# A change to a kernel

A Trainium2 kernel in Tile. Each change is traced through the code before it is run; then its result is given, and at the end why.

## The inputs

From the reference program:

~~~python
D_MODEL = 1024
BATCH = 1
SEQ = 256
DEPTH = 1
PLE_DIM = 256
MIX_WIDTH = D_MODEL
HG_WIDTH = D_MODEL // 2
HG_HEADS = 4
HG_DK = HG_WIDTH // HG_HEADS
HG_DV = HG_WIDTH // HG_HEADS
HG_CHUNK = 64
SB_WIDTH = MIX_WIDTH - HG_WIDTH
SB_HEADS = 8
SB_DH = SB_WIDTH // SB_HEADS
SB_BLOCK = 128
D_FF = -(-8 * D_MODEL // (3 * 256)) * 256
IN_COLS = 4 * HG_WIDTH + 3 * SB_WIDTH
EPS = 1e-6
D_MIX = D_MODEL
D_LRU = D_MIX // 2
LRU_HEADS = 8
LRU_HEAD_DIM = D_LRU // LRU_HEADS
CONV_WIDTH = 4
LRU_C = 8.0
D_GLA = D_MIX - D_LRU
GLA_HEADS = 4
GLA_DV = D_GLA // GLA_HEADS
GLA_DK = GLA_DV // 2
GLA_GATE_RANK = 16
GLA_GATE_NORM = 16.0
GLA_CHUNK = 64
N_GROUPS = 4
EXPERTS_PER_GROUP = 8
N_EXPERTS = N_GROUPS * EXPERTS_PER_GROUP
TOP_K = 2
D_EXPERT = D_MODEL // 2
MOE_BLOCK = 256
D_IN_PROJ = 2 * D_LRU + 2 * GLA_HEADS * GLA_DK + 2 * D_GLA + GLA_GATE_RANK
_drawn_inputs = setup_inputs
def setup_inputs(seed=0):
    out = dict(first_inputs(seed))
    for name, value in second_inputs(seed + 1).items():
        if name != "x":
            out[name + "_2"] = value
    return out
def setup_inputs(seed=0):
    import zlib
    import numpy as np
    out = dict(_drawn_inputs(seed))
    spreads = {}
    factors = {'conv_b_2': 3.393,
     'lru_br_2': 23.312,
     'lru_bi_2': 7.56,
     'gla_ba_2': 8.0,
     'b_coarse_2': 28.581,
     'b_fine_2': 8.0}
    for name, (base, spread) in spreads.items():
        noise = np.random.default_rng([zlib.crc32(name.encode()), seed]).standard_normal(out[name].shape)
        drawn = base * np.exp(spread * noise) if base else spread * noise
        out[name] = __import__('jax').numpy.asarray(drawn.astype(out[name].dtype))
    for name, factor in factors.items():
        out[name] = (out[name] * factor).astype(out[name].dtype)
    return out
~~~

## The kernel

This version passes the check below. Parts that the changes do not touch are left out, as marked.

~~~python
from contextlib import ExitStack
import concourse.bass as bass
import concourse.tile as tile
from concourse import mybir
from concourse._compat import with_exitstack
F32 = mybir.dt.float32
F32R = mybir.dt.float32r
BF16 = mybir.dt.bfloat16
I32 = mybir.dt.int32
AF = mybir.ActivationFunctionType
ALU = mybir.AluOpType
AX = mybir.AxisListType
PSUM = bass.MemoryType.PSUM
SP = mybir.EngineType.SP
P = 128
EPS = 1e-6
NEG = -1e30
# ... lines 18 to 24 stand in the diff
    dbg = dbg or (lambda name, ap: None)
    V, S, G, T = nc.vector, nc.scalar, nc.gpsimd, nc.tensor
    def pool(stack, name, bufs=1, **kw):
        return stack.enter_context(tc.tile_pool(name=name, bufs=bufs, reuse_waits="tile", **kw))
    const = pool(ctx, "const")
    res = pool(ctx, "res", 2)
    small = pool(ctx, "small", 4)
    ps = pool(ctx, "ps", 8, space=PSUM)
    dram = ctx.enter_context(tc.tile_pool(name="dram", bufs=1, space=bass.MemoryType.DRAM))
# ... lines 34 to 40 stand in the diff
        return f"{s}_{uid[0]}"
    def pst():
        return ps.tile([P, 512], F32, tag="ps", name=nm("ps"))
    def fl(t):
        return t.rearrange("p a t -> p (a t)")
    def kview(w):
        return w.rearrange("(j p) c -> p j c", p=P)
    raw_p = pool(st1, "wraw", 4)
    spl_p = pool(st1, "wspl", 2)
    w_in, w_ada = kview(d["w_in"][0]), kview(d["w_ada_2"][0])
    w_o, w_gu = kview(d["w_out"][0]), kview(d["w_gate_up"][0])
# ... lines 52 to 69 left out
    for i, sl in enumerate(SLABS):
# ... lines 71 to 90 left out
    def split(hi, lo, src, lo_eng=None):
# ... lines 92 to 94 left out
        lo_eng.tensor_tensor(lo, src, hi.bitcast(F32), op=ALU.subtract)
    def advance(n_load, n_split):
        while st["loaded"] < min(n_load, len(plan)):
            key, src, shape, _ = plan[st["loaded"]]
# ... lines 99 to 102 left out
        while st["split"] < min(n_split, len(plan)):
            key, src, shape, two = plan[st["split"]]
            if two:
                hi = spl_p.tile([P] + shape, F32R, tag="whi", name=nm("whi"))
                lo = spl_p.tile([P] + shape, F32R, tag="wlo", name=nm("wlo"))
# ... lines 108 to 117 left out
    x0 = res.tile([P, 2, 1024], F32, tag="res", name="x0")
    xin = d["x"][0].rearrange("(a p) f -> p a f", p=P)
    for a in range(2):
        nc.sync.dma_start(x0[:, a, :], xin[:, a, :])
    def bcast_row(src, pl=None, eng=None, n=1024):
# ... lines 123 to 129 stand in the diff
    G.memset(ones, 1.0)
    G.affine_select(out=ident, in_=ones, compare_op=ALU.is_equal, fill=0.0, base=0,
                    pattern=[[-1, P]], channel_multiplier=1)
    sel4 = big.tile([P, 8, 32], F32, name="sel4", bufs=1)
# ... lines 134 to 136 left out
    vec = const.tile([64, P], F32, name="vec")
# ... lines 138 to 151 left out
    for name, src, n in vsrc:
        nc.sync.dma_start(vec[r0:r0 + n, :], src)
        vcols[name] = (r0, n)
        r0 += n
    col = const.tile([P, 64], F32, name="col")
    def vcol(name, i=0, n=1):
        a = vcols[name][0] + i
        return col[:, a:a + n]
    def rsqrt_cols(ss, n, inv):
        m = small.tile([P, n], F32, tag=f"rm{n}", name=nm("rm"))
# ... lines 162 to 175 stand in the diff
            self.c = c
            self.ss = small.tile([P, 2, c], F32, tag=f"ssq{c}", name=nm("ssq"))
        def add(self, a, i, src, junk):
            S.activation(junk, src, AF.Square, accum_out=self.ss[:, a, i:i + 1])
        def rsqrt(self, n):
            s2 = self.ss[:, :, 0]
            if self.c > 1:
# ... lines 183 to 204 stand in the diff
        T.matmul(o, l[1], r[0], start=False, stop=stop)
    def fm_half(o, w, u, m):
        for j in range(8):
# ... lines 208 to 225 left out
    def weave(main, fill, every=1, count=1):
        for i, _ in enumerate(main):
            if i % every == every - 1:
                for _ in range(count):
                    next(fill, None)
# ... lines 231 to 242 stand in the diff
    oT_lo = op_.tile([P, 8, 256], F32R, name="oT_lo")
    mix_stack = ExitStack()
    mp = pool(mix_stack, "mix")
    mp2 = pool(mix_stack, "mix2", 2)
    it_t = mp.tile([P, P], I32, name="it_t")
    G.iota(it_t, [[1, P]], base=0, channel_multiplier=0)
    it_s = mp.tile([P, P], I32, name="it_s")
    G.iota(it_s, [[0, P]], base=0, channel_multiplier=1)
    xor = mp.tile([P, P], I32, name="xor")
    V.tensor_tensor(xor, it_t, it_s, op=ALU.bitwise_xor)
    G.affine_select(out=xor, in_=xor, compare_op=ALU.is_gt, fill=0, base=0,
                    pattern=[[1, P]], channel_multiplier=-1)
# ... lines 255 to 258 left out
        V.tensor_scalar(lmask[h], xor, float(h), None, op0=ALU.is_ge)
# ... lines 260 to 264 left out
    G.affine_select(out=negm, in_=negm, compare_op=ALU.is_gt, fill=NEG, base=0,
                    pattern=[[-1, P]], channel_multiplier=1)
# ... lines 267 to 301 left out
        S.activation(fl(KR[g]), pf, AF.Sigmoid, scale=-1.0)
# ... lines 303 to 311 left out
        V.tensor_tensor(fl(q0[g]), sq, pq, op=ALU.mult)
        V.tensor_tensor(fl(QD[g]), fl(q0[g]), fl(f[g]), op=ALU.mult)
# ... lines 314 to 330 left out
        for dst, i in ((sv, SV), (vi, HI)):
# ... lines 332 to 406 left out
        pc = pst()
# ... lines 408 to 427 left out
    scale = 64 ** -0.5
    sb_at = {}
    def sb_scores():
        for hp in range(4):
# ... lines 432 to 443 left out
                be = mp2.tile([P, 384], F32, tag="be", name=nm("be"))
# ... lines 445 to 454 left out
            for r in range(2):
                pt = pst()
# ... lines 457 to 462 left out
    def sb_out():
        for g in range(2):
# ... lines 465 to 477 left out
            for m in range(2):
                i = 2 * g + m
                src = o2[:, m * 256:(m + 1) * 256]
# ... lines 481 to 519 left out
    def mod_row(n, pl=None):
        i = mod_names.index(n)
        return bcast_row(mod_d[0, 1024 * i:1024 * i + 1024], pl)
# ... lines 523 to 536 left out
    s4 = small.tile([P, 4], F32, tag="s4", name="s4", bufs=1)
    V.tensor_reduce(s4, ssq.rearrange("p w a g -> p (w a) g"), axis=AX.X, op=ALU.add)
    rs4 = rsqrt_cols(s4, 4, 1.0 / 512)
# ... lines 540 to 546 stand in the diff
    mixt = mop.tile([P, 2, 1024], F32, name="mixt")
    ssm = SumSq(4)
    for cb in range(4):
        w = take("out", 256 * cb)
        top, bot = pst(), pst()
        tm_pair(top, w, (oT_hi, oT_lo), range(0, 4))
        tm_pair(bot, w, (oT_hi, oT_lo), range(4, 8))
        cs_ = slice(256 * cb, 256 * cb + 256)
        for a in range(2):
            dst = mixt[:, a, cs_]
            S.activation(dst, top[:, 256 * a:256 * a + 256], AF.Copy, scale=rs4[:, a:a + 1])
            V.scalar_tensor_tensor(dst, bot[:, 256 * a:256 * a + 256], rs4[:, 2 + a:3 + a], dst,
                                   op0=ALU.mult, op1=ALU.add)
            junk = mop2.tile([P, 256], F32, tag="jk", name=nm("jk"))
            ssm.add(a, cb, dst, junk)
        G.tensor_tensor(mixt[:, :, cs_], mixt[:, :, cs_], w_post[:, cs_].unsqueeze(1).to_broadcast([P, 2, 256]),
                        op=ALU.mult)
    modB = modulation(MOD_B)
    next(modB)
    next(modB)
# ... lines 567 to 585 stand in the diff
    hid_hi = fp.tile([P, 22, 256], F32R, name="hid_hi")
    hid_lo = fp.tile([P, 22, 256], F32R, name="hid_lo")
    def gate_up(i):
        pg = pst()
        fm_pair(pg, take("gu", 256 * i), uT)
        pu = pst()
        fm_pair(pu, take("gu", 2816 + 256 * i), uT)
        sl = fp2.tile([P, 512], F32, tag="sl", name=nm("sl"))
        S.activation(sl, pg, AF.Silu)
        V.tensor_tensor(sl, sl, pu, op=ALU.mult)
        split(fl(hid_hi[:, 2 * i:2 * i + 2, :]), fl(hid_lo[:, 2 * i:2 * i + 2, :]), sl)
# ... lines 597 to 599 left out
    for i, n in enumerate(("lru_wr_2", "lru_wi_2")):
        G.memset(bd[i], 0.0)
        src = d[n][0].rearrange("(a two) i j -> two i a j", two=2)
# ... lines 603 to 616 left out
    gmask = c2.tile([P, P], I32, name="gmask")
    G.memset(gmask, 1)
    G.affine_select(out=gmask, in_=gmask, compare_op=ALU.is_ge, fill=0, base=0,
                    pattern=[[1, P]], channel_multiplier=-1)
# ... lines 621 to 624 left out
    S.activation(lm[:, 0:4], lm[:, 0:4], AF.Exp, scale=-1.0)
    S.activation(lm[:, 0:4], lm[:, 0:4], AF.Ln, bias=1.0)
    V.tensor_scalar(lm[:, 4:8], lam, -1.0, 0.0, op0=ALU.mult, op1=ALU.max)
# ... lines 628 to 658 stand in the diff
    p_sb = fp.tile([P, 2, 256], F32, name="p_sb")
    nc.sync.dma_start(p_sb, d["p"][0, 0].rearrange("(a p) f -> p a f", p=P))
    acc = [[pst() for n in range(2)] for a in range(2)]
# ... lines 662 to 671 left out
    for a in range(2):
        for n in range(2):
            junk = fp2.tile([P, 512], F32, tag="sl", name=nm("jk"))
            ssy.add(a, n, acc[a][n], junk)
    pT = [fp.tile([P, 2, 256], F32R, name=f"pT{i}") for i in range(2)]
    pt = pst()
# ... lines 678 to 681 left out
    V.tensor_tensor(fl(pT[1]), pt, fl(pT[0]).bitcast(F32), op=ALU.subtract)
    rs = ssy.rsqrt(1024)
    h2 = res.tile([P, 2, 1024], F32, tag="res", name="h2")
    for a in range(2):
        for n in range(2):
            cs_ = slice(512 * n, 512 * n + 512)
# ... lines 688 to 692 left out
    pp1 = pool(ple, "ple", side="right")
    pp2 = pool(ple, "ple2", 2, side="right")
    pps = pp1.tile([P, 2, 1024], F32, name="pps")
    for a in range(2):
        for n in range(2):
            po = pst()
            for k in range(2):
                mm3(po, (pT[0][:, k, a * P:(a + 1) * P], pT[1][:, k, a * P:(a + 1) * P]),
                    (wpp[0][:, k, 512 * n:512 * n + 512], wpp[1][:, k, 512 * n:512 * n + 512]),
                    k == 0, k == 1)
            S.copy(pps[:, a, 512 * n:512 * n + 512], po)
    drain(modulation(MOD_C))
    hT = transposed(h2)
# ... lines 706 to 713 stand in the diff
        po = pst()
        tm_pair(po, w, hT)
        sgm = pp2.tile([P, 2, 256], F32, tag="sgm", name=nm("sgm"))
        S.activation(fl(sgm), po, AF.Sigmoid)
        cs_ = slice(256 * cb, 256 * cb + 256)
        V.tensor_tensor(sgm, sgm, pps[:, :, cs_], op=ALU.mult)
# ... lines 720 to 736 stand in the diff
    def load_expert(i, e, k):
        j = wsrc[k].shape[1] // P
        nc.sync.dma_start(W[3 * (i % 3) + k], wsrc[k][e].rearrange("o (p j) f -> p (o j f)", j=j))
    def open_w(n):
        wp = pool(mo, nm("mw"), side="right")
        for i in range(len(W), len(W) + n):
            W.append(wp.tile([P, 4096], F32, name=f"mw{i}"))
            if i < 3 * N_STATIC:
                load_expert(i // 3, slice(i // 3, i // 3 + 1), i % 3)
    mts = ExitStack()
# ... lines 747 to 753 stand in the diff
    gp = pool(gla, "gla")
    pl = pst()
    for a in range(2):
        for j in range(8):
            mm3(pl[:, 16 * a:16 * a + 16], (uT[0][:, j, a * P:(a + 1) * P], uT[1][:, j, a * P:(a + 1) * P]),
                (wlh[:, j, :], wll[:, j, :]), j == 0, j == 7)
    glt = gp.tile([P, 32], F32, name="glt")
    V.tensor_copy(glt, pl[:, :32])
    pl = pst()
    for a in range(2):
        T.transpose(pl[0:16, a * P:(a + 1) * P], glt[:, 16 * a:16 * a + 16], ident)
# ... lines 765 to 777 left out
    S.activation(fl(la), fl(la), AF.Exp, scale=-1.0)
    S.activation(fl(la), fl(la), AF.Ln, bias=1.0)
    V.tensor_tensor(fl(mn), fl(mn), fl(la), op=ALU.subtract)
    bcum = la
    V.tensor_tensor_scan(fl(bcum), rst_gl, fl(mn), 0.0, op0=ALU.mult, op1=ALU.add)
# ... lines 783 to 788 left out
    S.activation(fl(eb), fl(bcum), AF.Exp, scale=1.0 / 16)
    S.activation(fl(enb), fl(bcum), AF.Exp, scale=-1.0 / 16)
    S.activation(fl(ebl), fl(ebl), AF.Exp, scale=1.0 / 16)
    eb4 = fl(eb).rearrange("p (c i) -> p c i", i=64)
    kneg, kdec = enb, ebl
    V.tensor_tensor(fl(kneg), pk, fl(enb), op=ALU.mult)
    V.tensor_tensor(fl(kdec), pk, fl(ebl), op=ALU.mult)
# ... lines 796 to 802 left out
    for g in range(2):
        px = pst()
# ... lines 805 to 815 left out
    def slabs2():
        for g in range(2):
            pv = pst()
# ... lines 819 to 823 left out
        for g in range(2):
# ... lines 825 to 829 left out
            for a in range(2):
                dst = sgo[:, a, 256 * g:256 * g + 256]
# ... lines 832 to 863 left out
    def lru_gate(w, dst, bn):
        for g in range(2):
            pr = pst()
# ... lines 867 to 870 left out
    def mixers2():
        yield
        pt = pst()
# ... lines 874 to 883 left out
        G.tensor_tensor(fl(ig), fl(ig), fl(xc), op=ALU.mult)
# ... lines 885 to 888 left out
        for c in range(3):
# ... lines 890 to 897 left out
            for r in range(2):
                rr, cr = slice(64 * r, 64 * r + 64), slice(r * P, (r + 1) * P)
# ... lines 900 to 905 left out
        G.tensor_tensor(fl(rg), fl(av), fl(av), op=ALU.mult)
        yield
        V.scalar_tensor_tensor(fl(tv_), fl(rg), 1.0, fl(tv_), op0=ALU.add, op1=ALU.mult)
# ... lines 909 to 911 left out
        for a in range(2):
            po = pst()
# ... lines 914 to 923 left out
            for hh in range(4):
                junk = gp.tile([P, P], F32, tag="junk", name=nm("junk"))
                S.activation(junk, po[:, hh * P:(hh + 1) * P], AF.Square,
                             accum_out=ss8[:, 4 * a + hh:4 * a + hh + 1])
            og_ps.append(po)
            yield
        G.tensor_tensor(fl(tv_), fl(tv_), fl(ig), op=ALU.mult)
        G.memset(av[:, :, 0:1], 0.0)
        V.tensor_tensor_scan(fl(ig), fl(av), fl(tv_), 0.0, op0=ALU.mult, op1=ALU.add)
# ... lines 933 to 945 left out
    for j in range(0, 4, 2):
        pt = pst()
        for k in range(2):
            for a in range(2):
                T.transpose(pt[:, k * 256 + a * P:k * 256 + (a + 1) * P],
                            sgo[:, a, (j + k) * P:(j + k + 1) * P], ident)
        hi_ = fl(mT_hi[:, 4 + j:6 + j, :])
        S.copy(hi_, pt)
        V.tensor_tensor(fl(mT_lo[:, 4 + j:6 + j, :]), pt, hi_.bitcast(F32), op=ALU.subtract)
# ... lines 955 to 957 left out
    gla.close()
    lru.close()
    advance(len(plan), 0)
    open_w(3)
    xs = ExitStack()
# ... lines 963 to 970 stand in the diff
        tm_pair(po, w, (mT_hi, mT_lo))
        cs_ = slice(256 * cb, 256 * cb + 256)
# ... lines 973 to 1205 stand in the diff
        S.activation(xg.rearrange("p j s -> p (j s)"), x3[:, a], AF.Square, accum_out=ssf)
        rs = rsqrt_cols(ssf, 1, 1.0 / 1024)
        V.scalar_tensor_tensor(x3[:, a], x3[:, a], rs, rowF, op0=ALU.mult, op1=ALU.mult)
        nc.sync.dma_start(out[0].rearrange("(a p) f -> p a f", p=P)[:, a, :], x3[:, a])
    mo.close()
_INS = [
    "x", "p", "attn_pre_norm", "w_in", "hg_lower_gamma", "hg_out_norm", "sb_out_norm", "w_out",
    "attn_post_norm", "ffn_pre_norm", "w_gate_up", "w_down", "ffn_post_norm", "ple_proj",
    "ple_gate", "c_2", "w_ada_2", "b_ada_2", "g_mix_2", "g_ffn_2", "g_final_2", "w_in_2",
    "conv_w_2", "conv_b_2", "lru_wr_2", "lru_br_2", "lru_wi_2", "lru_bi_2", "lru_lambda_2",
    "gla_wa2_2", "gla_ba_2", "gla_gnorm_2", "w_out_2", "w_coarse_2", "b_coarse_2", "w_fine_2",
# ... lines 1217 to 1234 left out
~~~

## The check

Each version is built for the chip and then run in the instruction-level simulator with its race detector on. The run must end, and the outputs must be finite and agree with the reference within bounds. A version can fail by a data race, a semaphore race, a deadlock, NaN or inf, wrong values, a read of memory that it has not written, or a refusal by the build. The simulator fills memory that was never written with NaN and refuses most reads of bytes that still belong to an earlier tile. Tile gives a tile its slot at its first write; tiles of one tag take their slots in the order in which the code first writes them, while other ready work may be reordered; a deadlock over slots is found when the kernel is built. The race detector takes semaphore waits and drains, with what follows from them, as order. Queue order serves between TensorE's matmuls and transposes, except in the row-tile case below; on another engine it does not order a compute instruction's write after an earlier compute instruction's read, whatever the distance. It also counts as data races, when nothing orders them, two engines on one PSUM bank and 32-partition quadrant, reads included; two matmuls from different row tiles of one tiling mode into one bank and quadrant; and two Pool instructions in which different Q7 cores both read or both write the same 16 partitions, the cores being counted from each operand's start partition. A wait on an engine's compute instruction covers its earlier compute instructions. Most reads of SBUF or PSUM bytes last written under another tensor's name are refused, padding included.

## Change 1, to the kernel above

~~~diff
--- before.py
+++ after.py
@@ -18,7 +18,7 @@
 N_EXP = 32
 MAXPOS = 40
 N_STATIC = 3
-MIN_PAIRS = 5
+MINPOS = 8
 @with_exitstack
 def blocks_kernel(ctx: ExitStack, tc: tile.TileContext, d, out, dbg=None):
     nc = tc.nc
@@ -34,7 +34,7 @@
     mod_d = dram.tile([1, 6144], F32, name="mod_d")
     st1 = ctx.enter_context(ExitStack())
     big = pool(st1, "big", 2)
-    rows = pool(st1, "rows", 3)
+    rows = pool(st1, "rows", 2)
     uid = [0]
     def nm(s):
         uid[0] += 1
@@ -123,7 +123,9 @@
         t = (pl or rows).tile([P, n], F32, tag="row" if pl is None else nm("rowt"), name=nm("row"))
         (eng or nc.sync).dma_start(t, src.partition_broadcast(P))
         return t
-    w_pre = bcast_row(d["attn_pre_norm"][0])
+    npre = const.tile([16, P], F32, name="npre")
+    for i, n in enumerate(("attn_pre_norm", "ffn_pre_norm")):
+        nc.sync.dma_start(npre[8 * i:8 * i + 8, :], d[n][0].rearrange("(a p) -> a p", p=P))
     advance(3, 0)
     ident = const.tile([P, P], F32, name="ident")
     ones = const.tile([P, P], F32, name="ones")
@@ -162,14 +164,20 @@
         V.tensor_scalar(m, ss, inv, EPS, op0=ALU.mult, op1=ALU.add)
         ti = small.tile([P, n], I32, tag=f"ri{n}", name=nm("ri"))
         V.tensor_scalar(ti, m.bitcast(I32), 1, None, op0=ALU.logical_shift_right)
+        mh = small.tile([P, n], F32, tag=f"rh{n}", name=nm("rh"))
+        V.tensor_scalar(mh, m, -0.5, None, op0=ALU.mult)
         y = small.tile([P, n], F32, tag=f"ry{n}", name=nm("ry"))
         V.tensor_scalar(y.bitcast(I32), ti, -1.0, float(0x5F3759DF), op0=ALU.mult, op1=ALU.add)
         t = small.tile([P, n], F32, tag=f"rt{n}", name=nm("rt"))
         for _ in range(3):
-            V.tensor_tensor(t, y, y, op=ALU.mult)
-            V.tensor_tensor(t, t, m, op=ALU.mult)
-            V.tensor_scalar(t, t, -0.5, 1.5, op0=ALU.mult, op1=ALU.add)
-            V.tensor_tensor(y, y, t, op=ALU.mult)
+            if n <= 2:
+                for i in range(n):
+                    c = slice(i, i + 1)
+                    V.scalar_tensor_tensor(t[:, c], y[:, c], mh[:, c], y[:, c], op0=ALU.mult, op1=ALU.mult)
+            else:
+                V.tensor_tensor(t, y, y, op=ALU.mult)
+                V.tensor_tensor(t, t, mh, op=ALU.mult)
+            V.scalar_tensor_tensor(y, t, 1.5, y, op0=ALU.add, op1=ALU.mult)
         return y
     class SumSq:
         def __init__(self, c):
@@ -183,22 +191,42 @@
                 s2 = small.tile([P, 2], F32, tag="ss2", name=nm("ss2"))
                 V.tensor_reduce(s2, self.ss, axis=AX.X, op=ALU.add)
             return rsqrt_cols(s2, 2, 1.0 / n)
-    def transposed(src):
+    def transposed(src, fac=None, off=None, pl=None):
         hi = big.tile([P, 8, 256], F32R, tag="uTh", name=nm("uTh"), bufs=1)
         lo = big.tile([P, 8, 256], F32R, tag="uTl", name=nm("uTl"), bufs=1)
-        for j in range(0, 8, 2):
-            pt = pst()
+        pts = [pst() for j in range(4)]
+        for a in range(2):
+            for j in range(8):
+                T.transpose(pts[j // 2][:, j % 2 * 256 + a * P:j % 2 * 256 + (a + 1) * P],
+                            src[:, a, j * P:(j + 1) * P], ident)
+        for j, pt in zip(range(0, 8, 2), pts):
+            if fac is None:
+                h = fl(hi[:, j:j + 2, :])
+                S.copy(h, pt)
+                V.tensor_tensor(fl(lo[:, j:j + 2, :]), pt, h.bitcast(F32), op=ALU.subtract)
+                continue
             for k in range(2):
-                for a in range(2):
-                    T.transpose(pt[:, k * 256 + a * P:k * 256 + (a + 1) * P],
-                                src[:, a, (j + k) * P:(j + k + 1) * P], ident)
-            h = fl(hi[:, j:j + 2, :])
-            S.copy(h, pt)
-            V.tensor_tensor(fl(lo[:, j:j + 2, :]), pt, h.bitcast(F32), op=ALU.subtract)
+                i, p_ = j + k, pt[:, k * 256:(k + 1) * 256]
+                if off is None:
+                    S.activation(hi[:, i, :], p_, AF.Copy, scale=fac[:, i:i + 1])
+                    V.scalar_tensor_tensor(lo[:, i, :], p_, fac[:, i:i + 1], hi[:, i, :].bitcast(F32),
+                                           op0=ALU.mult, op1=ALU.subtract)
+                else:
+                    S.activation(hi[:, i, :], p_, AF.Identity, scale=fac[:, i:i + 1], bias=off[:, i:i + 1])
+                    t = pl.tile([P, 256], F32, tag="aff", name=nm("aff"), bufs=2)
+                    V.tensor_scalar(t, p_, fac[:, i:i + 1], off[:, i:i + 1], op0=ALU.mult, op1=ALU.add)
+                    V.tensor_tensor(lo[:, i, :], t, hi[:, i, :].bitcast(F32), op=ALU.subtract)
         return hi, lo
+    def columns(rows_, name, pl=const):
+        n = rows_.shape[0]
+        pt = pst()
+        T.transpose(pt[:, :n], rows_, ident[:n, :n])
+        c = pl.tile([P, n], F32, name=name)
+        V.tensor_copy(c, pt[:, :n])
+        return c
     def scaled(u, src, rs):
-        V.tensor_scalar(u[:, 0, :], src[:, 0, :], rs[:, 0:1], None, op0=ALU.mult)
-        S.activation(u[:, 1, :], src[:, 1, :], AF.Copy, scale=rs[:, 1:2])
+        V.tensor_scalar(u[:, 0, :], src[:, 0, :], rs[0], None, op0=ALU.mult)
+        S.activation(u[:, 1, :], src[:, 1, :], AF.Copy, scale=rs[1])
     def mm3(o, l, r, start, stop):
         T.matmul(o, l[0], r[0], start=start, stop=False)
         T.matmul(o, l[0], r[1], start=False, stop=False)
@@ -231,12 +259,13 @@
     ssx = SumSq(1)
     with tc.tile_pool(name="n0", bufs=1, reuse_waits="tile") as n0:
         u = n0.tile([P, 2, 1024], F32, name="u0")
-        xw = n0.tile([P, 2, 1024], F32, name="xw0")
+        rs = []
         for a in range(2):
             ssx.add(a, 0, x0[:, a, :], u[:, a, :])
-            V.tensor_tensor(xw[:, a, :], x0[:, a, :], w_pre, op=ALU.mult)
-        scaled(u, xw, ssx.rsqrt(1024))
-        uT = transposed(u)
+            rs.append(rsqrt_cols(ssx.ss[:, a, :], 1, 1.0 / 1024))
+        npc = columns(npre, "npc")
+        scaled(u, x0, rs)
+        uT = transposed(u, npc[:, 0:8])
     o_stack = ExitStack()
     op_ = pool(o_stack, "op")
     oT_hi = op_.tile([P, 8, 256], F32R, name="oT_hi")
@@ -540,7 +569,6 @@
     dbg("oT", oT_hi.bitcast(F32))
     mix_stack.close()
     w_post = bcast_row(d["attn_post_norm"][0])
-    w_fpre = bcast_row(d["ffn_pre_norm"][0])
     mo = ExitStack()
     mop = pool(mo, "mo")
     mop2 = pool(mo, "mo2", 2)
@@ -567,19 +595,21 @@
     rs = ssm.rsqrt(1024)
     h1 = res.tile([P, 2, 1024], F32, tag="res", name="h1")
     ssh = SumSq(1)
-    hw = mop.tile([P, 2, 1024], F32, name="hw")
+    us = mop.tile([P, 2, 1024], F32, name="us")
+    rs2 = []
     for a in range(2):
         V.scalar_tensor_tensor(h1[:, a, :], mixt[:, a, :], rs[:, a:a + 1], x0[:, a, :],
                                op0=ALU.mult, op1=ALU.add)
         ssh.add(a, 0, h1[:, a, :], mixt[:, a, :])
-        (V if a else G).tensor_tensor(hw[:, a, :], h1[:, a, :], w_fpre, op=ALU.mult)
+        rs2.append(rsqrt_cols(ssh.ss[:, a, :], 1, 1.0 / 1024))
     drain(modB)
-    scaled(hw, hw, ssh.rsqrt(1024))
-    uT = transposed(hw)
+    scaled(us, h1, rs2)
+    uT = transposed(us, npc[:, 8:16])
     dbg("h1", h1)
     mo.close()
     o_stack.close()
     c2 = pool(st1, "c2")
+    late = pool(ctx, "late", side="right")
     ffn = ExitStack()
     fp = pool(ffn, "ffn")
     fp2 = pool(ffn, "ffn2", 2)
@@ -628,31 +658,29 @@
     V.tensor_tensor(lm[:, 0:4], lm[:, 0:4], lm[:, 4:8], op=ALU.add)
     V.tensor_scalar(lm[:, 4:8], lm[:, 0:4], 8.0, None, op0=ALU.mult)
     V.tensor_scalar(lm[:, 8:12], lm[:, 0:4], -8.0, None, op0=ALU.mult)
-    wr = const.tile([P, 8, 36], F32, name="wr")
+    wr = late.tile([P, 8, 40], F32, name="wr")
+    G.memset(wr[:, :, 4:8], 0.0)
     nc.sync.dma_start(wr[:, :, 0:4], kview(d["w_coarse_2"][0]))
-    nc.sync.dma_start(wr[:, :, 4:36], kview(d["w_fine_2"][0]))
-    br = const.tile([1, 36], F32, name="br")
+    nc.sync.dma_start(wr[:, :, 8:40], kview(d["w_fine_2"][0]))
+    br = late.tile([1, 40], F32, name="br")
+    G.memset(br, NEG)
     nc.sync.dma_start(br[:, 0:4], d["b_coarse_2"])
-    nc.sync.dma_start(br[:, 4:36], d["b_fine_2"])
-    sut = const.tile([P, P], F32, name="sut")
+    nc.sync.dma_start(br[:, 8:40], d["b_fine_2"])
+    sut = late.tile([P, P], F32, name="sut")
     G.affine_select(out=sut, in_=ones, compare_op=ALU.is_gt, fill=0.0, base=0,
                     pattern=[[1, P]], channel_multiplier=-1)
-    iot = const.tile([P, P], F32, name="iot")
+    iot = late.tile([P, P], F32, name="iot")
     G.iota(iot, [[1, P]], base=0, channel_multiplier=0, allow_small_or_imprecise_dtypes=True)
-    desc = const.tile([P, 36], F32, name="desc")
-    G.iota(desc[:, 0:32], [[-1, 32]], base=32, channel_multiplier=0, allow_small_or_imprecise_dtypes=True)
-    G.iota(desc[:, 32:36], [[-1, 4]], base=4, channel_multiplier=0, allow_small_or_imprecise_dtypes=True)
-    qx = const.tile([P, 4], F32, name="qx")
+    qx = late.tile([P, 4], F32, name="qx")
     for r in range(4):
         G.memset(qx[32 * r:32 * r + 32, 0:1], 64.0 * r)
         G.iota(qx[32 * r:32 * r + 32, 1:2], [[0, 1]], base=0, channel_multiplier=1,
                allow_small_or_imprecise_dtypes=True)
     G.memset(qx[0:N_STATIC, 0:1], -1.0)
-    evm = const.tile([P, P], F32, name="evm")
+    evm = late.tile([P, P], F32, name="evm")
     V.tensor_copy(evm, qx[:, 1:2].to_broadcast([P, P]))
-    NP = MAXPOS // 2
-    off = const.tile([P, NP], F32, name="off")
-    G.iota(off, [[P, NP]], base=0, channel_multiplier=0, allow_small_or_imprecise_dtypes=True)
+    off = late.tile([P, MAXPOS // 2], F32, name="off")
+    G.iota(off, [[P, MAXPOS // 2]], base=0, channel_multiplier=0, allow_small_or_imprecise_dtypes=True)
     for i in range(3, 11):
         gate_up(i)
     w_fpost = bcast_row(d["ffn_post_norm"][0])
@@ -706,8 +734,10 @@
     ffn.close()
     dbg("h2", h2)
     x2 = res.tile([P, 2, 1024], F32, tag="res", name="x2")
-    xA = pp1.tile([P, 2, 1024], F32, name="xA")
-    rowA, rowB = mod_row("A1"), mod_row("B1")
+    us = pp1.tile([P, 2, 1024], F32, name="us2")
+    ab = small.tile([16, P], F32, tag="ab", name="ab1", bufs=1)
+    nc.sync.dma_start(ab, mod_d[0, 0:2048].rearrange("(a p) -> a p", p=P))
+    ab1 = columns(ab, "ab1c", pp1)
     ss2 = SumSq(4)
     for cb in range(4):
         w = take("pg", 256 * cb)
@@ -720,17 +750,13 @@
         V.tensor_tensor(x2[:, :, cs_], sgm, h2[:, :, cs_], op=ALU.add)
         for a in range(2):
             ss2.add(a, cb, x2[:, a, cs_], sgm[:, a, :])
-        G.tensor_tensor(xA[:, :, cs_], x2[:, :, cs_], rowA[:, cs_].unsqueeze(1).to_broadcast([P, 2, 256]),
-                        op=ALU.mult)
     dbg("x2", x2)
     modD = modulation(MOD_D)
     next(modD)
     rs = ss2.rsqrt(1024)
-    for a in range(2):
-        V.scalar_tensor_tensor(xA[:, a, :], xA[:, a, :], rs[:, a:a + 1], rowB, op0=ALU.mult, op1=ALU.add)
+    scaled(us, x2, [rs[:, a:a + 1] for a in range(2)])
     drain(modD)
-    dbg("hin", xA)
-    uT = transposed(xA)
+    uT = transposed(us, ab1[:, 8:16], ab1[:, 0:8], pp2)
     ple.close()
     W, wsrc = [], [d["w_gate_2"][0], d["w_up_2"][0], d["w_down_2"][0]]
     mo = ExitStack()
@@ -747,7 +773,20 @@
     mtp = pool(mts, "mt")
     mT_hi = mtp.tile([P, 8, 256], F32R, name="mT_hi")
     mT_lo = mtp.tile([P, 8, 256], F32R, name="mT_lo")
-    rowG1, rowA2, rowB2 = mod_row("G1"), mod_row("A2"), mod_row("B2")
+    rowG1 = mod_row("G1")
+    ab = small.tile([16, P], F32, tag="ab", name="ab2", bufs=1)
+    nc.sync.dma_start(ab, mod_d[0, 3072:5120].rearrange("(a p) -> a p", p=P))
+    ab2 = columns(ab, "ab2c", mtp)
+    abp = late.tile([P, 2, 8], F32, name="abp")
+    nc.sync.dma_start(abp, mod_d[0, 3072:5120].rearrange("(r p j) -> p r j", r=2, j=8))
+    wA = mtp.tile([P, 8, 40], F32, name="wA")
+    V.tensor_tensor(wA, wr, ab2[:, 8:16].unsqueeze(2).to_broadcast([P, 8, 40]), op=ALU.mult)
+    cB = late.tile([P, 40], F32, name="cB")
+    pc = pst()
+    for j in range(8):
+        T.matmul(pc[:, :40], ab2[:, j:j + 1].to_broadcast([P, P]), wr[:, j, :], start=j == 0, stop=False)
+    T.matmul(pc[:, :40], ones[0:1, :], br, start=False, stop=True)
+    V.tensor_copy(cB, pc[:, :40])
     lru = ExitStack()
     lp = pool(lru, "lru")
     gla = ExitStack()
@@ -963,8 +1002,19 @@
     xsp = pool(xs, "xs")
     xsp2 = pool(xs, "xs2", 2)
     x3 = res.tile([P, 2, 1024], F32, tag="res", name="x3")
-    xA = xsp.tile([P, 2, 1024], F32, name="xA2")
     ss3 = SumSq(4)
+    plg = pst()
+    def logits(cb):
+        pt = pst()
+        for k in range(2):
+            j = 2 * cb + k
+            for a in range(2):
+                T.transpose(pt[:, k * 256 + a * P:k * 256 + (a + 1) * P], x3[:, a, j * P:(j + 1) * P], ident)
+        xT = xsp2.tile([P, 2, 256], F32, tag="xT", name=nm("xT"))
+        S.copy(fl(xT), pt)
+        for k in range(2):
+            j = 2 * cb + k
+            T.matmul(plg[:40, :256], wA[:, j, :], xT[:, k, :], start=j == 0, stop=j == 7)
     for cb in range(4):
         w = take("out2", 256 * cb)
         po = pst()
@@ -973,233 +1023,229 @@
         V.tensor_tensor(x3[:, :, cs_], po.rearrange("p (a c) -> p a c", a=2),
                         rowG1[:, cs_].unsqueeze(1).to_broadcast([P, 2, 256]), op=ALU.mult)
         V.tensor_tensor(x3[:, :, cs_], x3[:, :, cs_], x2[:, :, cs_], op=ALU.add)
+        if cb:
+            logits(cb - 1)
         for a in range(2):
             junk = xsp2.tile([P, 256], F32, tag="jk", name=nm("jk"))
             ss3.add(a, cb, x3[:, a, cs_], junk)
-        G.tensor_tensor(xA[:, :, cs_], x3[:, :, cs_], rowA2[:, cs_].unsqueeze(1).to_broadcast([P, 2, 256]),
-                        op=ALU.mult)
+    logits(3)
     dbg("x3", x3)
-    rs = ss3.rsqrt(1024)
-    h2m = res.tile([P, 2, 1024], F32, tag="res", name="h2m")
-    for a in range(2):
-        V.scalar_tensor_tensor(h2m[:, a, :], xA[:, a, :], rs[:, a:a + 1], rowB2, op0=ALU.mult, op1=ALU.add)
-    dbg("h2m", h2m)
+    rs3 = ss3.rsqrt(1024)
+    lT = xsp.tile([40, 256], F32, name="lT")
+    V.tensor_copy(lT, plg[:40, :256])
+    pl = pst()
+    for a in range(2):
+        T.transpose(pl[:, 40 * a:40 * a + 40], lT[:, a * P:(a + 1) * P], ident[:40, :40])
+    L = late.tile([P, 2, 40], F32, name="L")
+    for a in range(2):
+        V.scalar_tensor_tensor(L[:, a], pl[:, 40 * a:40 * a + 40], rs3[:, a:a + 1], cB, op0=ALU.mult, op1=ALU.add)
+    dbg("L", L)
     xs.close()
     mts.close()
     st1.close()
     open_w(9 - len(W))
     mp = pool(mo, "moe")
-    hhi = mp.tile([P, 2, 8, P], F32R, name="hhi")
-    hlo = mp.tile([P, 2, 8, P], F32R, name="hlo")
+    xp3 = res.tile([P, 2, 8, P], F32, tag="res", name="xp3")
+    for a in range(2):
+        S.copy(xp3[:, a], x3[:, a, :].rearrange("t (p j) -> t j p", j=8))
     rowG2 = mod_row("G2", mp)
+    rowF = bcast_row(d["g_final_2"], mp)
     rk = ExitStack()
-    rp = pool(rk, "router")
-    h2T = rp.tile([P, 8, 256], F32, name="h2T")
-    for j in range(0, 8, 2):
-        pt = pst()
+    rp = pool(rk, "router", side="right")
+    def top(src, n, name):
+        mx = rp.tile([P, 2, 8], F32, name=name + "m")
+        ix = rp.tile([P, 2, 8], mybir.dt.uint32, name=name + "i")
+        for a in range(2):
+            V.max(mx[:, a], src[:, a])
+        for a in range(2):
+            V.max_index(ix[:, a], mx[:, a], src[:, a])
+        fx = rp.tile([P, 2, n], F32, name=name + "f")
+        V.tensor_copy(fx, ix[:, :, 0:n])
+        return mx, fx
+    cm, cf = top(L[:, :, 0:8], 1, "c")
+    fm = rp.tile([P, 2, 32], F32, name="fm")
+    pen = rp.tile([P, 2, 4], F32, name="pen")
+    for a in range(2):
+        V.tensor_scalar(pen[:, a], iot[:, 0:4], cf[:, a, :], NEG, op0=ALU.not_equal, op1=ALU.mult)
+    V.tensor_tensor(fm.rearrange("p a (g e) -> p (a g) e", g=4), L[:, :, 8:40].rearrange("p a (g e) -> p a g e", g=4),
+                    pen.unsqueeze(3).to_broadcast([P, 2, 4, 8]), op=ALU.add)
+    fmx, ef = top(fm, 2, "t")
+    M4 = rp.tile([P, 2, 4, 32], F32, name="M4")
+    M = M4[:, :, 0, :]
+    O1 = rp.tile([P, 2, 32], F32, name="O1")
+    for a in range(2):
+        V.tensor_scalar(O1[:, a], iot[:, 0:32], ef[:, a, 0:1], None, op0=ALU.is_equal)
+        V.scalar_tensor_tensor(M4[:, a], iot[:, 0:32].unsqueeze(1).to_broadcast([P, 4, 32]), ef[:, a, 1:2],
+                               O1[:, a].unsqueeze(1).to_broadcast([P, 4, 32]), op0=ALU.is_equal, op1=ALU.add)
+    pr_ = pst()
+    pc = pst()
+    for a in range(2):
+        T.matmul(pc[:, 0:2], M4[:, a].rearrange("p r e -> p (r e)"), ones[:, 0:2], start=a == 0, stop=a == 1)
+    T.matmul(pr_[:, 0:32], sut, M[:, 0, :], start=True, stop=True)
+    T.matmul(pr_[:, 32:64], ones, M[:, 0, :], start=True, stop=False)
+    T.matmul(pr_[:, 32:64], sut, M[:, 1, :], start=False, stop=True)
+    act = rp.tile([P, 2], F32, name="act")
+    V.tensor_tensor(act, pc[:, 0:2], qx[:, 0:1].to_broadcast([P, 2]), op=ALU.is_gt)
+    pp_ = pst()
+    actb = act[:, 0:1].to_broadcast([P, P])
+    T.matmul(pp_[:, 0:P], actb, sut, start=True, stop=True)
+    T.matmul(pp_[:, P:P + 2], actb, ones[:, 0:2], start=True, stop=True)
+    T.matmul(pp_[:, P + 2:P + 4], sut, act, start=True, stop=True)
+    rank = rp.tile([P, 2, 2], F32, name="rank")
+    junk = rp.tile([P, P], F32, name="rjunk")
+    for a in range(2):
         for k in range(2):
+            V.scalar_tensor_tensor(junk[:, 0:32], iot[:, 0:32], ef[:, a, k:k + 1], pr_[:, 32 * a:32 * a + 32],
+                                   op0=ALU.is_equal, op1=ALU.mult, accum_out=rank[:, a, k:k + 1])
+    rnd = rp.tile([P, 2, 2], F32, name="rnd")
+    V.tensor_scalar(rnd, rank, 64.0, None, op0=ALU.is_ge)
+    for r in (128.0, 192.0):
+        V.scalar_tensor_tensor(rnd, rank, r, rnd, op0=ALU.is_ge, op1=ALU.add)
+    qk = rp.tile([P, 2, 2], F32, name="qk")
+    V.scalar_tensor_tensor(qk, rnd, 32.0, ef, op0=ALU.mult, op1=ALU.add)
+    V.scalar_tensor_tensor(rank, rnd, -64.0, rank, op0=ALU.mult, op1=ALU.add)
+    posk = rp.tile([P, 2, 2], F32, name="posk")
+    for a in range(2):
+        for k in range(2):
+            V.scalar_tensor_tensor(junk, iot, qk[:, a, k:k + 1], pp_[:, 0:P],
+                                   op0=ALU.is_equal, op1=ALU.mult, accum_out=posk[:, a, k:k + 1])
+    dst = mp.tile([P, 2, 2], F32, name="dst")
+    V.scalar_tensor_tensor(dst, posk, 64.0, rank, op0=ALU.mult, op1=ALU.add)
+    dbg("dst", dst)
+    mq = pool(mo, "moe2", 2)
+    GT = mq.tile([P, 2, 256], F32, name="GT", bufs=1)
+    xg = mq.tile([P, 8, P], F32, name="xg", bufs=1)
+    Y = mq.tile([P, 1024], F32, name="Y", bufs=1)
+    Gr = mq.tile([P, 2, P], F32, name="Gr", bufs=1)
+    Gws = [mq.tile([P, 2, 3 * 64], F32, name=f"Gw{i}", bufs=1) for i in range(2)]
+    wt = mp.tile([P, 2, 2], F32, name="wt")
+    dsh = mp.tile([P, 4, MAXPOS // 2], F32, name="dsh")
+    rsg = mp.tile([P, 2], F32, name="rsg")
+    V.tensor_copy(rsg, rs3)
+    def one_hot(out_, t, a, p_, w):
+        s_ = [dsh[:, 2 * a + k, p_:p_ + 1] if p_ else dst[:, a, k:k + 1] for k in range(2)]
+        V.tensor_scalar(out_, iot, s_[0], w(0), op0=ALU.is_equal, op1=ALU.mult)
+        V.tensor_scalar(t, iot, s_[1], w(1), op0=ALU.is_equal, op1=ALU.mult)
+        V.tensor_tensor(out_, out_, t, op=ALU.add)
+    def slots(p_):
+        for a in range(2):
+            t = mq.tile([P, P], F32, tag="g1", name=nm("g1"))
+            one_hot(Gr[:, a], t, a, p_, lambda k: rsg[:, a:a + 1])
+    def weights(p_):
+        Gw = Gws[p_ % 2]
+        for a in range(2):
+            t = mq.tile([P, P], F32, tag="g1", name=nm("g1"))
+            one_hot(Gw[:, a, 0:P], t, a, p_, lambda k: wt[:, a, k:k + 1])
+            S.copy(Gw[:, a, 128:192], Gw[:, a, 0:64])
+    def gather(jh):
+        px = pst()
+        for jj in range(4):
             for a in range(2):
-                T.transpose(pt[:, k * 256 + a * P:k * 256 + (a + 1) * P],
-                            h2m[:, a, (j + k) * P:(j + k + 1) * P], ident)
-        S.copy(fl(h2T[:, j:j + 2, :]), pt)
-    for a in range(2):
-        hv = h2m[:, a, :].rearrange("t (p j) -> t j p", j=8)
-        S.copy(hhi[:, a], hv)
-        V.tensor_tensor(hlo[:, a], hv, hhi[:, a].bitcast(F32), op=ALU.subtract)
-    pl = pst()
-    for a in range(2):
-        o = pl[:, 36 * a:36 * a + 36]
-        for j in range(8):
-            T.matmul(o, h2T[:, j, a * P:(a + 1) * P], wr[:, j, :], start=j == 0, stop=False)
-        T.matmul(o, ones[0:1, :], br, start=False, stop=True)
-    L = rp.tile([P, 2, 36], F32, name="L")
-    V.tensor_copy(L.rearrange("p a c -> p (a c)"), pl[:, 0:72])
-    dbg("L", L)
-    def bc(t, n):
-        return t.unsqueeze(2).to_broadcast([P, 2, n])
-    def first_max(src, n, dcol, name):
-        m = rp.tile([P, 2], F32, name=name + "m")
-        V.tensor_reduce(m, src, axis=AX.X, op=ALU.max)
-        oh = rp.tile([P, 2, n], F32, name=name + "oh")
-        V.tensor_tensor(oh, src, bc(m, n), op=ALU.is_equal)
-        V.tensor_tensor(oh, oh, desc[:, dcol:dcol + n].unsqueeze(1).to_broadcast([P, 2, n]), op=ALU.mult)
-        k = rp.tile([P, 2], F32, name=name + "k")
-        V.tensor_reduce(k, oh, axis=AX.X, op=ALU.max)
-        V.tensor_tensor(oh, oh, bc(k, n), op=ALU.is_equal)
-        return m, oh
-    cl = L[:, :, 0:4]
-    cm, cg = first_max(cl, 4, 32, "c")
+                T.matmul(px[:, jj * P:(jj + 1) * P], xp3[:, a, 4 * jh + jj, :], Gr[:, a], start=a == 0, stop=a == 1)
+        for jj in range(4):
+            j = 4 * jh + jj
+            S.activation(xg[:, j, :], px[:, jj * P:(jj + 1) * P], AF.Identity,
+                         scale=abp[:, 1, j:j + 1], bias=abp[:, 0, j:j + 1])
+    slots(0)
+    gather(0)
+    gather(1)
+    prow = rp.tile([P, 4], F32, name="prow")
+    V.tensor_copy(prow, pp_[:, P:P + 4])
+    oh = rp.tile([P, MAXPOS], F32, name="oh")
+    V.tensor_scalar(oh, iot[:, 0:MAXPOS], prow[:, 2:3], act[:, 0:1], op0=ALU.is_equal, op1=ALU.mult)
+    pe = pst()
+    T.matmul(pe[:, 0:MAXPOS], evm, oh, start=True, stop=True)
+    ei = mp.tile([1, MAXPOS + 1], I32, name="ei")
+    V.tensor_copy(ei[:, 0:MAXPOS], pe[0:1, 0:MAXPOS])
+    V.tensor_copy(ei[:, MAXPOS:MAXPOS + 1], prow[0:1, 0:1])
+    dbg("ei", ei)
     ce = rp.tile([P, 2, 4], F32, name="ce")
-    V.tensor_tensor(ce, cl, bc(cm, 4), op=ALU.subtract)
+    V.tensor_tensor(ce, L[:, :, 0:4], cm[:, :, 0:1].to_broadcast([P, 2, 4]), op=ALU.subtract)
     S.activation(ce, ce, AF.Exp)
     pg_ = rp.tile([P, 2], F32, name="pg_")
     V.tensor_reduce(pg_, ce, axis=AX.X, op=ALU.add)
-    V.tensor_scalar(cg, cg, -1.0, -NEG, op0=ALU.add, op1=ALU.mult)
-    fm = rp.tile([P, 2, 32], F32, name="fm")
-    for a in range(2):
-        V.tensor_tensor(fm[:, a].rearrange("p (g e) -> p g e", g=4),
-                        L[:, a, 4:36].rearrange("p (g e) -> p g e", g=4),
-                        cg[:, a].unsqueeze(2).to_broadcast([P, 4, 8]), op=ALU.add)
-    m1, O1 = first_max(fm, 32, 0, "f1")
-    fm2 = rp.tile([P, 2, 32], F32, name="fm2")
-    V.scalar_tensor_tensor(fm2, O1, 3 * NEG, fm, op0=ALU.mult, op1=ALU.add)
-    m2, O2 = first_max(fm2, 32, 0, "f2")
-    wt = mp.tile([P, 2, 2], F32, name="wt")
     e2 = rp.tile([P, 2], F32, name="e2")
-    V.tensor_tensor(e2, m2, m1, op=ALU.subtract)
+    V.tensor_tensor(e2, fmx[:, :, 1], fmx[:, :, 0], op=ALU.subtract)
     S.activation(e2, e2, AF.Exp)
     dn = rp.tile([P, 2], F32, name="dn")
     V.scalar_tensor_tensor(dn, e2, 1.0, pg_, op0=ALU.add, op1=ALU.mult)
     V.reciprocal(wt[:, :, 0], dn)
     V.tensor_tensor(wt[:, :, 1], wt[:, :, 0], e2, op=ALU.mult)
-    M = rp.tile([P, 2, 32], F32, name="M")
-    V.tensor_tensor(M, O1, O2, op=ALU.add)
-    pr_ = pst()
-    T.matmul(pr_[:, 0:32], sut, M[:, 0, :], start=True, stop=True)
-    T.matmul(pr_[:, 32:64], ones, M[:, 0, :], start=True, stop=False)
-    T.matmul(pr_[:, 32:64], sut, M[:, 1, :], start=False, stop=True)
-    M4 = rp.tile([P, 2, 4, 32], F32, name="M4")
-    for a in range(2):
-        V.tensor_copy(M4[:, a], M[:, a].unsqueeze(1).to_broadcast([P, 4, 32]))
-    pc = pst()
-    for a in range(2):
-        T.matmul(pc[:, 0:2], M4[:, a].rearrange("p r e -> p (r e)"), ones[:, 0:2], start=a == 0, stop=a == 1)
-    act = rp.tile([P, 2], F32, name="act")
-    V.tensor_tensor(act, pc[:, 0:2], qx[:, 0:1].to_broadcast([P, 2]), op=ALU.is_gt)
-    actb = rp.tile([P, P], F32, name="actb")
-    V.tensor_copy(actb, act[:, 0:1].to_broadcast([P, P]))
-    pp_ = pst()
-    T.matmul(pp_[:, 0:P], actb, sut, start=True, stop=True)
-    T.matmul(pp_[:, P:P + 2], actb, ones[:, 0:2], start=True, stop=True)
-    T.matmul(pp_[:, P + 2:P + 4], sut, act, start=True, stop=True)
-    prow = rp.tile([P, P + 4], F32, name="prow")
-    V.tensor_copy(prow, pp_[:, 0:P + 4])
-    oh = rp.tile([P, MAXPOS], F32, name="oh")
-    V.tensor_scalar(oh, iot[:, 0:MAXPOS], prow[:, P + 2:P + 3], act[:, 0:1], op0=ALU.is_equal, op1=ALU.mult)
-    pe = pst()
-    T.matmul(pe[:, 0:MAXPOS], evm, oh, start=True, stop=True)
-    ei = mp.tile([1, MAXPOS + 1], I32, name="ei")
-    V.tensor_copy(ei[:, 0:MAXPOS], pe[0:1, 0:MAXPOS])
-    V.tensor_copy(ei[:, MAXPOS:MAXPOS + 1], prow[0:1, P:P + 1])
-    dbg("ei", ei)
-    Q = rp.tile([P, 4, 32], F32, name="Q")
-    for r in range(4):
-        V.tensor_scalar(Q[:, r, :], prow[:, 32 * r:32 * r + 32], -1.0 * r, 64.0, op0=ALU.add, op1=ALU.mult)
-    Qd = rp.tile([P, 3, 32], F32, name="Qd")
-    V.tensor_tensor(Qd, Q[:, 1:4, :], Q[:, 0:3, :], op=ALU.subtract)
-    rank = rp.tile([P, 2, 32], F32, name="rank")
-    V.tensor_copy(rank.rearrange("p a e -> p (a e)"), pr_[:, 0:64])
-    D = rp.tile([P, 2, 32], F32, name="D")
-    V.tensor_tensor(D, rank, Q[:, 0:1, :].to_broadcast([P, 2, 32]), op=ALU.add)
-    tmp = rp.tile([P, 2, 32], F32, name="tmp")
-    for r in range(1, 4):
-        for a in range(2):
-            V.scalar_tensor_tensor(tmp[:, a], rank[:, a], 64.0 * r, Qd[:, r - 1, :],
-                                   op0=ALU.is_ge, op1=ALU.mult)
-        V.tensor_tensor(D, D, tmp, op=ALU.add)
-    dst = rp.tile([P, 2, 2], F32, name="dst")
-    for k, O in enumerate((O1, O2)):
-        V.tensor_tensor(tmp, O, D, op=ALU.mult)
-        V.tensor_reduce(dst[:, :, k], tmp, axis=AX.X, op=ALU.add)
-    dbg("dst", dst)
     dbg("wt", wt)
-    dsh = mp.tile([P, 4, NP], F32, name="dsh")
+    weights(0)
     for i in range(4):
         V.tensor_scalar(dsh[:, i, :], off, -1.0, dst[:, i // 2, i % 2:i % 2 + 1], op0=ALU.mult, op1=ALU.add)
-    rk.close()
     npos = nc.values_load(ei[0:1, MAXPOS:MAXPOS + 1], min_val=N_STATIC, max_val=MAXPOS)
-    mq = pool(mo, "moe2", 2)
-    yr = res.tile([P, 2, 1024], F32, tag="res", name="yr")
-    Y, rowF = yr[:, 0], yr[:, 1]
-    nc.sync.dma_start(rowF, d["g_final_2"].partition_broadcast(P))
     def load_pos(i):
         e = nc.values_load(ei[0:1, i:i + 1], engines=[SP], min_val=0, max_val=N_EXP - 1)
         for k in range(3):
             load_expert(i, bass.ds(e, 1), k)
-    GT = mq.tile([P, 256], F32, name="GT", bufs=1)
-    xg = mq.tile([P, 8, P], F32, name="xg", bufs=1)
-    Gws = [mq.tile([P, 2, P], F32, name=f"Gw{i}", bufs=1) for i in range(2)]
-    def one_hots(pr):
-        Gw = Gws[pr % 2]
-        Gu = mq.tile([P, 2, P], F32R, tag="Gu", name=nm("Gu"), bufs=1)
-        g1 = mq.tile([P, P], F32, tag="g1", name=nm("g1"), bufs=1)
-        for a in range(2):
-            V.tensor_scalar(Gw[:, a], iot, dsh[:, 2 * a, pr:pr + 1], wt[:, a, 0:1],
-                            op0=ALU.is_equal, op1=ALU.mult)
-            V.tensor_scalar(g1, iot, dsh[:, 2 * a + 1, pr:pr + 1], wt[:, a, 1:2],
-                            op0=ALU.is_equal, op1=ALU.mult)
-            V.tensor_tensor(Gw[:, a], Gw[:, a], g1, op=ALU.add)
-            V.tensor_scalar(Gu[:, a], Gw[:, a], 0.0, None, op0=ALU.is_gt)
-        return Gu
-    def gather(Gu):
-        for jh in range(2):
-            px = pst()
-            for jj in range(4):
-                j = 4 * jh + jj
-                o = px[:, jj * P:(jj + 1) * P]
-                for a in range(2):
-                    T.matmul(o, hhi[:, a, j, :], Gu[:, a], start=a == 0, stop=False)
-                    T.matmul(o, hlo[:, a, j, :], Gu[:, a], start=False, stop=a == 1)
-            S.copy(xg[:, 4 * jh:4 * jh + 4, :].rearrange("p j s -> p (j s)"), px)
-    def scatter():
-        for a in range(2):
-            for n in range(2):
-                po = pst()
-                T.matmul(po, GT[:, a * P:(a + 1) * P], Y[:, 512 * n:512 * n + 512], start=True, stop=True)
-                dst_ = x3[:, a, 512 * n:512 * n + 512]
-                V.tensor_tensor(dst_, dst_, po, op=ALU.add)
-    def pair(pr):
-        wg, wu, wd = ([W[3 * ((2 * pr + r) % 3) + k] for r in range(2)] for k in range(3))
-        ph = []
-        for w in (wg, wu):
-            po = pst()
-            for j in range(8):
-                for r in range(2):
-                    T.matmul(po[64 * r:64 * r + 64, :], xg[:, j, 64 * r:64 * r + 64],
-                             w[r][:, 512 * j:512 * j + 512], start=j == 0, stop=j == 7)
-            ph.append(po)
-        Gu = one_hots(pr + 1) if pr + 1 < NP else None
-        hd = mq.tile([P, 512], F32, tag="hd", name=nm("hd"), bufs=1)
-        S.activation(hd, ph[0], AF.Silu)
-        V.tensor_tensor(hd, hd, ph[1], op=ALU.mult)
-        if pr:
-            scatter()
-        pt = pst()
-        Gw = Gws[pr % 2]
-        for a in range(2):
-            T.transpose(pt[:, a * P:(a + 1) * P], Gw[:, a], ident)
-        S.copy(GT, pt[:, :256])
-        hT_ = mq.tile([P, 4, P], F32, tag="hT_", name=nm("hT_"), bufs=1)
-        pt = pst()
-        hv = hd.rearrange("s (p j) -> s j p", j=4)
-        for j in range(4):
-            T.transpose(pt[:, j * P:(j + 1) * P], hv[:, j, :], ident)
-        S.copy(hT_.rearrange("p j s -> p (j s)"), pt)
-        if Gu is not None:
-            gather(Gu)
+    def scatter(a):
         for n in range(2):
             po = pst()
-            for j in range(4):
-                for r in range(2):
-                    T.matmul(po[64 * r:64 * r + 64, :], hT_[:, j, 64 * r:64 * r + 64],
-                             wd[r][:, 1024 * j + 512 * n:1024 * j + 512 * n + 512],
-                             start=j == 0, stop=j == 3)
-            cs_ = slice(512 * n, 512 * n + 512)
-            V.tensor_tensor(Y[:, cs_], po, rowG2[:, cs_], op=ALU.mult)
-        with ExitStack() as es:
-            for i in (2 * pr + 3, 2 * pr + 4):
-                if i < MAXPOS:
-                    if i >= 2 * MIN_PAIRS:
-                        es.enter_context(tc.If(npos > i))
-                    load_pos(i)
-    gather(one_hots(0))
-    for pr in range(MIN_PAIRS):
-        pair(pr)
+            T.matmul(po, GT[:, n, a * P:(a + 1) * P], Y[:, 512 * n:512 * n + 512], start=True, stop=True)
+            dst_ = x3[:, a, 512 * n:512 * n + 512]
+            V.tensor_tensor(dst_, dst_, po, op=ALU.add)
+    def position(i):
+        wg, wu, wd = (W[3 * (i % 3) + k] for k in range(3))
+        sl = slice(64 * (i % 2), 64 * (i % 2) + 64)
+        po = pst()
+        for j in range(8):
+            for r, w in enumerate((wg, wu)):
+                T.matmul(po[64 * r:64 * r + 64, :], xg[:, j, sl], w[:, 512 * j:512 * j + 512],
+                         start=j == 0, stop=j == 7)
+        if i % 2 == 0 and i + 2 < MAXPOS:
+            slots(i // 2 + 1)
+            weights(i // 2 + 1)
+        gu = mq.tile([P, 4, P], F32, tag="gu", name=nm("gu"), bufs=1)
+        gv, pv = gu.rearrange("s j p -> s p j"), po.rearrange("s (p j) -> s p j", j=4)
+        S.activation(gv[0:64], pv[0:64], AF.Silu)
+        V.tensor_copy(gv[64:128], pv[64:128])
+        def between(half):
+            if i % 2 == 0:
+                if i:
+                    scatter(half)
+            elif i + 1 < MAXPOS:
+                gather(half)
+        between(0)
+        pt = pst()
+        for j in range(4):
+            T.transpose(pt[:, j * P:(j + 1) * P], gu[:, j, :], ident)
+        hT_ = mq.tile([P, 4, P], F32, tag="hT_", name=nm("hT_"), bufs=1)
+        pt = pt.rearrange("p (j s) -> p j s", j=4)
+        S.copy(hT_, pt)
+        V.tensor_tensor(hT_[:, :, 0:64], hT_[:, :, 0:64], hT_[:, :, 64:128], op=ALU.mult)
+        between(1)
+        po = pst()
+        for j in range(4):
+            for h in range(2):
+                n = h ^ (i % 2)
+                T.matmul(po[64 * h:64 * h + 64, :], hT_[:, j, 0:64],
+                         wd[:, 1024 * j + 512 * n:1024 * j + 512 * n + 512], start=j == 0, stop=j == 3)
+        if i % 2 == 0:
+            pt = pst()
+            Gw = Gws[i // 2 % 2]
+            for a in range(2):
+                T.transpose(pt[:, a * P:(a + 1) * P], Gw[:, a, 0:128], ident)
+                T.transpose(pt[:, 256 + a * P:256 + (a + 1) * P], Gw[:, a, 64:192], ident)
+            S.copy(GT.rearrange("p n t -> p (n t)"), pt)
+        for h in range(2):
+            rr, cs_ = slice(64 * h, 64 * h + 64), slice(512 * (h ^ (i % 2)), 512 * (h ^ (i % 2)) + 512)
+            V.tensor_tensor(Y[rr, cs_], po[rr, :], rowG2[rr, cs_], op=ALU.mult)
+        if i + 3 < MAXPOS:
+            with ExitStack() as es:
+                if i + 3 >= MINPOS:
+                    es.enter_context(tc.If(npos > i + 3))
+                load_pos(i + 3)
+    rk.close()
+    for i in range(MINPOS):
+        position(i)
     with ExitStack() as ifs:
-        for pr in range(MIN_PAIRS, NP):
-            ifs.enter_context(tc.If(npos > 2 * pr))
-            pair(pr)
-    scatter()
+        for i in range(MINPOS, MAXPOS):
+            ifs.enter_context(tc.If(npos > i))
+            position(i)
+    scatter(0)
+    scatter(1)
     dbg("y", x3)
     for a in range(2):
         ssf = small.tile([P, 1], F32, tag="ssf", name=nm("ssf"))
~~~

### Trace

1. Hunks in order.
- `MIN_PAIRS` becomes `MINPOS = 8`; `rows` goes from 3 slots to 2.
- `npre` [16,128] replaces `w_pre`; `rsqrt_cols` gains `mh` and a fused Newton step.
- `transposed` opens four `ps` tiles and applies per-feature `fac`/`off`; `columns` is new; `scaled` takes a list.
- Both pre-norms use `npc`; `w_fpre` goes.
- New pool `late`; `wr`, `br` widen to 40 columns; `desc` goes.
- `xA`, `rowA`, `rowB` become `us2`, `ab1`; new `ab2`, `abp`, `wA`, `cB`.
- `logits` accumulates into `plg`; `L` moves to `late`.
- The router is rewritten (`max`, `max_index`, `accum_out`); `xp3` takes a `res` slot; `position` replaces `pair`.

2. `rsqrt_cols`. With mh = -m/2, t = y·mh·y and y = (t+1.5)·y, which is the old Newton step. One call holds one tile of each tag. The results `rs` and `rs2` hold two of four `ry1` slots. `rs3` is copied to `rsg` before the branches.

3. Slot counts. `rows`: `w_post`, `w_fpost` and `rowG1` remain in printed code, each with its last read before the next-but-one is written. `res`: x0, h1, h2, x2, x3, xp3. xp3 needs the slot of x2, last read in the `x3` add loop before the copy. `ps` in the out2 loop: `plg`, `po` and `pt`, three printed tiles of eight. In the router `pr_`, `pc`, `pp_`, two `px` and `pe` make six. `ab` has one slot: ab1 is read by its transpose long before ab2 is loaded.

4. `transposed` and `columns`. After the transpose, partition p of block i is feature 128i+p. `npre` row a holds features 128a..128a+127, so `npc[:, a]` matches. ScalarE and VectorE both read `pt`; Tile serializes two engines on one bank. `lo = p·fac − hi` reads `hi` after its write by data dependency. In the `off` branch, a rounding difference between `t` and `hi` ends up in `lo`.

5. Order inside `mod_d`. The code takes [0:1024] as `off`, [1024:2048] as `fac`, and 3072/4096 as B2/A2, which means B1, A1, G1, B2, A2, G2. `mod_names` is left out, so this cannot be tested. `drain(modulation(MOD_C))` stands before the first `ab` load and `drain(modD)` before the second; their contents are left out too.

6. `wr`, `br`, `cB`. `wr` columns 0:4 and 8:40 come by DMA and 4:8 by memset, so all 40 are written. `br` is memset whole, then two DMAs overwrite parts of it, a write-after-write on one tile that Tile tracks. `cB` columns 4:8 are -1e30, finite. The stationary operand `ab2[:, j:j+1].to_broadcast([P, P])` has step 0 in the free dimension; the Trainium skill does not say whether an fp32 matmul accepts that. This stays an open risk of refusal, and `actb` has the same form.

7. `logits`. `plg[:40, :256]` is one group in its own bank: start at j=0, stop at j=7. The transposes go to other banks. `lT` and `pl[:, 0:80]` read only written parts. L = rs·(x3·A·wr) + B·wr + br, equal to the old logits.

8. Router operands. `V.max` and `V.max_index` on `L[:, a, 0:8]` give a first index in 0..3, since the pads are -1e30. The `fm` add writes `fm.rearrange("p a (g e) -> p (a g) e")`, shape [P,8,8], from inputs of shape [P,2,4,8]. The element counts agree (64) and so does the order, but the shapes differ. Whether the builder demands equal shapes cannot be read from this code; a second refusal risk. `M4` is written by a `scalar_tensor_tensor` with two 3-D broadcast inputs, both starting at partition 0. Each `accum_out` instruction has one PSUM tensor input.

9. PSUM groups. `pr_[:, 0:32]` is complete before the start at 32:64 clears the bits. The Trainium skill, "PSUM — Partial Sum Buffer", says a start clears bits and leaves the data. `pp_` holds three single matmuls. In `gather` each jj group closes (a=0,1) before the next starts. In `position` the two groups lie on partitions 0:64 and 64:128, different quadrants and column tiles.

10. Positions. `pp_[:, q]` is the count of active slots below q. A token with rank 70 at expert 5 gets rnd=1, qk=37, rank 6, dst=64·pos(37)+6. With `qx` = 64r, slot 37 is active when count > 64, which holds. Σceil(count/64) ≤ 32+8 = `MAXPOS`. Positions 0..2 are experts 0..2, forced by `qx[0:3] = -1`. `prow[:, 0]` is the total and `prow[:, 2]` the own position, as before.

11. Gather. `Gr` carries rs, so px = x3·rs and `xg` = px·A+B with feature 8p+j, matching `abp` "(r p j)" and the weight layout "(p j)". Empty slots hold B, finite, and get weight zero. `slots(0)` and `weights(0)` use `dst`; `dsh` is first read in position 0, after its writes.

12. Loop, i=0. Gate goes to rows 0:64, up to 64:128, both from `xg` slots 0:64. `slots(1)` overwrites `Gr` after gather 0 has read it; `weights(1)` fills `Gws[1]`. `gu[s,j,p]` is hidden 4p+j; after the transpose columns 0:64 are gate and 64:128 up. Down: h=0 writes `Y[0:64, 0:512]`, h=1 writes `Y[64:128, 512:1024]`. `GT` comes from `Gws[0]`.

13. i=1. It reads slots 64:128, then gathers pair 1 over `xg`, a tracked write after read. h=0 writes `Y[0:64, 512:]`, h=1 `Y[64:128, 0:512]`. So half n=0 has the even position on rows 0:64, matching `GT[:,0]` from columns 0:128. Half n=1 has the odd position on rows 0:64, matching columns 64:192, where 128:192 copies 0:64. At i=2 both scatters precede the new `GT` and `Y` writes in program order. All of `Y` is written by then.

14. Loads. Position i loads i+3 into set i%3 after its own reads. Loads 3..7 are unconditional; an unused `ei` entry is 0, a legal expert with zero weights. Position 8 runs only when npos > 8, the condition of its load in position 5. If npos ≤ 8 the final scatter adds pair 3, complete.

15. Tail with odd npos, say 33. Position 32 writes half of `Y`; the other quarters keep position 31. Do they leak? They meet `GT` rows for slots 64:128 of pair 16, and no dst reaches 64·33, so the weights are zero on finite data. With even npos=32, position 30 built `GT` for pair 15 and position 31 completed `Y`; `weights(16)` touched only `Gws[0]`. At i=38 `slots` is skipped and at i=39 `gather` too.

16. Space in the MoE phase, per partition: `W` 144 KiB, `res` 16, two rows 8, `mq` about 19 (GT 2, xg 4, Y 4, Gr 1, Gws 3, g1 1, gu 2, hT_ 2), `late` about 4, router about 3, `const` and `small` about 7. Near 201 KiB of about 208. Earlier phases lose a `rows` slot; their totals cannot be formed.

17. Weighing. No fault follows from the printed lines. The open risks are refusals: the step-0 stationary operands, the differing shapes in the `fm` add, and `late` opened while `st1` pools are live on the other side. The riskiest new access is the final scatter over stale `Y`, closed by the `is_equal` one-hots in `one_hot`, which leave those `GT` rows zero. The version is expected to pass, with a refusal by the build the likeliest alternative.

Verdict before the run: it passes the check (chance of passing: 62 in 100).

### Result

The version passed the check.

## Why change 1 passed

A near version deadlocked:

~~~text
DeadlockException: Deadlock detected!
Tile fm_5450 (needed by I-5452, InstMax from kernel.py::1059) is waiting for a slot of tag 'fm' (without tag= or offset=, a tile's tag is its name) of pool 'router' (bufs=1); all of that tag's slots are held by fm_5445.
If the tiles on a line above must be live at the same time, raise bufs= for their tag or give some of them another tag.
  line 1277, in kernel: with tile.TileContext(nc) as tc:
~~~

From that version to this one:

~~~diff
--- before.py
+++ after.py
@@ -1070,5 +1070,5 @@
     V.tensor_tensor(fm.rearrange("p a (g e) -> p (a g) e", g=4), L[:, :, 8:40].rearrange("p a (g e) -> p a g e", g=4),
                     pen.unsqueeze(3).to_broadcast([P, 2, 4, 8]), op=ALU.add)
-    fmx, ef = top(fm, 2, "f")
+    fmx, ef = top(fm, 2, "t")
     M4 = rp.tile([P, 2, 4, 32], F32, name="M4")
     M = M4[:, :, 0, :]
~~~

The tightest place is pool `router`, opened as `rp = pool(rk, "router", side="right")` with the default `bufs=1`. The message states the rule: a tile without `tag=` or `offset=` takes its name as its tag, and here each tag has one slot. `top` builds names by joining: `name + "m"`, `name + "i"`, `name + "f"`.

In the near version `top(fm, 2, "f")` names `mx` "fm", the name of its own input `fm = rp.tile([P, 2, 32], F32, name="fm")`. `V.max(mx[:, a], src[:, a])` is the first write of `mx` and also a read of `fm`. The new tile needs the slot that `fm` holds until that instruction and the later `max_index` have read it. The message shows this pair: `fm_5450`, needed by `I-5452, InstMax`, waits for tag 'fm', held by `fm_5445`.

This version calls `top(fm, 2, "t")`, giving "tm", "ti", "tf". The first call gives "cm", "ci", "cf". The other names in the pool (fm, pen, M4, O1, act, rank, rjunk, rnd, qk, posk, prow, oh, ce, pg_, e2, dn) all differ from these six, so no router tile waits for another's slot. The step-0 stationary operands and the `fm` add with unequal shapes were built and simulated; their behaviour on the chip is not run.

The trace in hindsight. The pass was forecast without the check that mattered: step 3 counted `rows`, `res`, `ps` and `ab` but never the joined names in `router`. Steps 9 to 15 closed the PSUM, index and tail risks correctly. Step 2, "`rs` and `rs2` hold two of four `ry1` slots", stands: each list holds two tiles, and the two lists are live at separate times. Step 16, "two rows 8", stands: `rowG2` and `rowF` are tiles of pool `moe`, and `st1.close()` has already closed `rows`; the total rested on estimates for `const` and `small`. Step 5 rested on the left-out `mod_names`. The result settles the three refusal doubts of steps 6, 8 and 17 for the build.

To carry over. Where a helper builds tile names by joining strings in a pool with one slot per tag, write out every resulting name and compare it with the pool's other names, above all with the inputs of the instruction that first writes the new tile.
